# A change to a kernel

A Trainium2 kernel in Tile. Each change is traced through the code before it is run; then its result is given, and at the end why.

## The inputs

From the reference program:

~~~python
D_MODEL = 1024
BATCH = 1
SEQ = 256
DEPTH = 2
CTX_LEN = 256
GRID_W = 64
HEAD_DIM = 64
ROPE_BASE = 10000.0
EPS = 1e-6
CHUNK = 128
D_RET = D_MODEL // 2
D_MLSTM = D_MODEL // 2
H_RET = D_RET // HEAD_DIM
H_MLSTM = D_MLSTM // HEAD_DIM
CONV_W = 3
AB_IN = 4 * D_RET + 4 * D_MLSTM + 4 * H_MLSTM
AB_SPLITS = tuple(int(s) for s in np.cumsum([D_RET] * 4 + [D_MLSTM] * 4))
H_ATTN = D_MODEL // HEAD_DIM
H_KV = 4
GQA_G = H_ATTN // H_KV
WINDOW = 128
BLK = 128
ATTN_IN = D_MODEL + 2 * H_KV * HEAD_DIM
D_FF = ((8 * D_MODEL // 3 + 255) // 256) * 256
N_MIXERS = 2
N_LAYERS_A = (DEPTH + 1) // 2
N_LAYERS_B = DEPTH // 2
N_MOD = 6
MLA_HEADS = 16
Q_LORA = 512
KV_LORA = 256
QK_NOPE = 64
QK_ROPE = 32
V_HEAD = 64
ROPE_THETA = 10000.0
Q_BLOCK = 128
MASK_VALUE = -1e30
GDN_HEADS = 8
GDN_DK = 128
GDN_DV = 128
CONV_K = 4
CHUNK_2 = 64
D_FF_2 = 2816
N_EXPERTS = 8
TOP_K = 2
D_FF_EXPERT = 1408
MLA_IN = Q_LORA + KV_LORA + QK_ROPE
_drawn_inputs = setup_inputs
def setup_inputs(seed=0):
    out = dict(first_inputs(seed))
    for name, value in second_inputs(seed + 1).items():
        if name != "x":
            out[name + "_2"] = value
    return out
def setup_inputs(seed=0):
    import zlib
    import numpy as np
    out = dict(_drawn_inputs(seed))
    spreads = {}
    factors = {'norm_w': 3.653,
     'ret_norm_w': 6.27,
     'mlstm_conv_b': 8.0,
     'mlstm_norm_w': 8.0,
     'attn_q_norm_w': 8.0,
     'attn_k_norm_w': 8.0,
     'attn_sink': 8.0,
     'norm_mix_2': 2.932,
     'mla_q_norm_2': 7.936,
     'mla_kv_norm_2': 3.218,
     'gdn_out_norm_2': 10.787,
     'norm_ffn_2': 8.0}
    for name, (base, spread) in spreads.items():
        noise = np.random.default_rng([zlib.crc32(name.encode()), seed]).standard_normal(out[name].shape)
        drawn = base * np.exp(spread * noise) if base else spread * noise
        out[name] = __import__('jax').numpy.asarray(drawn.astype(out[name].dtype))
    for name, factor in factors.items():
        out[name] = (out[name] * factor).astype(out[name].dtype)
    return out
~~~

## The kernel

This version passes the check below. Parts that the changes do not touch are left out, as marked.

~~~python
import itertools
import math
from contextlib import ExitStack
import numpy as np
import concourse.bass as bass
import concourse.tile as tile
from concourse import mybir
F32 = mybir.dt.float32
FR = mybir.dt.float32r
I32 = mybir.dt.int32
U32 = mybir.dt.uint32
AF = mybir.ActivationFunctionType
# ... lines 13 to 15 left out
P = 128
D = 1024
# ... lines 18 to 138 left out
def weight_order(where, part):
    n = lambda pack: range(len(where[pack]))
    down = lambda pack: [(pack, i, where[pack][i][1] // D) for i in n(pack)]
    up = lambda pack, k=4: [(pack, i, k) for i in n(pack)]
# ... lines 143 to 164 left out
def host_consts():
# ... lines 166 to 173 left out
    inv = (f(10000.0) ** (-np.arange(16, dtype=f) / f(16))).astype(f)
# ... lines 175 to 230 left out
class Route:
# ... lines 232 to 269 left out
        vec = k.nc.vector
# ... lines 271 to 275 left out
        vec.scalar_tensor_tensor(out=lg, in0=self.logits[b], scalar=self.job.r[b], in1=self.br, op0=ALU.mult, op1=ALU.add)
# ... lines 277 to 285 left out
        vec.tensor_tensor(out=sel[:, b], in0=one1, in1=one2, op=ALU.add)
        self.two[b] = one1, one2, m1, m2
    def soften(self, b):
        k = self.k
        gp = k.nc.gpsimd
        one1, one2, m1, m2 = self.two[b]
        w1, w2 = k.tiny(1), k.tiny(1)
        gp.tensor_tensor(out=w2, in0=m2, in1=m1, op=ALU.subtract)
        gp.tensor_tensor(out=w2, in0=k.e, in1=w2, op=ALU.pow)
        gp.tensor_scalar(w1, w2, 1.0, None, ALU.add)
        gp.tensor_tensor(out=w1, in0=w1, in1=k.minus, op=ALU.pow)
        gp.tensor_tensor(out=w2, in0=w2, in1=w1, op=ALU.mult)
        gp.tensor_scalar(one1, one1, w1, None, ALU.mult)
        gp.tensor_scalar(one2, one2, w2, None, ALU.mult)
        gp.tensor_tensor(out=self.wt[:, b], in0=one1, in1=one2, op=ALU.add)
# ... lines 301 to 335 left out
        vec, pe = k.nc.vector, k.nc.tensor
# ... lines 337 to 341 left out
        vec.tensor_reduce(out=cnt, in_=pn, axis=AX.X, op=ALU.max)
# ... lines 343 to 356 left out
        self.hi, self.lo, self.f, self.room = [None] * n, [None] * n, {}, None
# ... lines 358 to 396 left out
class Kern:
# ... lines 398 to 421 left out
    def t(self, pool, shape, tag, dt=F32, bufs=1):
        return pool.tile(shape, dt, tag=tag, name=self.uid(tag), bufs=bufs)
# ... lines 424 to 437 left out
    def col(self, name, i=0, n=1):
        g, at, _ = self.where["cols"][name]
        return self.grp[g][:, at + i:at + i + n]
    def raw(self, pack, i, c0, c1):
        o, w = self.where[pack][i]
        if self.loan and self.at + len(self.ready) >= self.loan[0]:
            t = self.loan.pop()()
# ... lines 445 to 451 left out
    def split(self, src, hi, lo):
        self.first = self.nc.scalar.copy(hi, src)
        return self.nc.vector.tensor_tensor(out=lo, in0=src, in1=hi.bitcast(F32), op=ALU.subtract)
    def wk(self, pack, i, k, lo=0, hi=None):
        n = self.where[pack][i][1] // k
        step = max(1, 1024 // n)
        for k0 in range(lo, hi or k, step):
# ... lines 459 to 461 left out
            now = self.ready.pop(0)
            for c in range(now[0].shape[1] // n):
                yield [z[:, c * n:c * n + n] for z in now]
    def ahead(self, n):
        while len(self.ready) < n and self.at + len(self.ready) < len(self.order):
# ... lines 467 to 473 left out
            lo = self.t(pool, [P, 1024], "wlo", FR, bufs=bufs)[:, :w]
            self.split(r, hi, lo)
            self.ready.append((hi, lo))
    def take(self, ws):
        self.look = 0
        ws = list(ws)
# ... lines 480 to 486 left out
    def fill(self, n=1):
        for _ in range(n):
            while self.filler:
                try:
                    self.loaded = next(self.filler[0])
                    if not self.loaded:
                        break
                except StopIteration:
                    self.filler.pop(0)
    def prefill(self):
        if self.filler and self.filler[0] in self.adas and not self.loaded:
            self.loaded = next(self.filler[0], None)
    def fill_all(self):
        while self.filler:
            self.fill()
    def pipe(self, gens, lag=1, fill=0, newest=False, side=(), until=1000, last=iter(())):
        gens, live, r = list(gens), [], 0
        while gens or live:
            if gens and r % lag == 0:
                live.append(gens.pop(0))
            elif not gens:
                next(last, None)
            for g in (reversed(list(live)) if newest else list(live)):
                try:
                    next(g)
                except StopIteration:
                    live.remove(g)
            while side and next(side[0], 1):
                side.pop(0)
            if r < until or not gens:
                self.fill(fill)
# ... lines 518 to 524 left out
        vec = self.nc.gpsimd
# ... lines 526 to 548 left out
    def head_r(self, xs, H, dim, mult, eps):
        n = len(xs)
        v = self.tiny(n * H)
        for i, x in enumerate(xs):
            sq = self.w512(H * dim).rearrange("p (h e) -> p h e", h=H)
            self.nc.scalar.activation(sq, x, AF.Square)
            self.nc.vector.tensor_reduce(out=v[:, H * i:H * i + H], in_=sq, axis=AX.X, op=ALU.add)
# ... lines 556 to 559 left out
        vec = self.nc.vector
        c = _log1p_coeffs()
        vec.tensor_scalar(p, e, c[-1], c[-2], ALU.mult, ALU.add)
        vec.tensor_tensor(out=p, in0=p, in1=e, op=ALU.mult)
# ... lines 564 to 591 left out
    def mod(self, l, pieces, m, *a):
        g = (self.ada if l else self.ada0)(l, pieces, m, *a)
        self.adas.append(g)
        self.filler.append(g)
    def ada0(self, l, halves, m, eager=False):
        nc = self.nc
        late = None
        for pc, h in halves:
# ... lines 600 to 622 left out
            if gate:
                t = self.w512()
                nc.scalar.copy(t, pa)
# ... lines 626 to 628 left out
            else:
                acc = two[:, 0].bitcast(F32)
                nc.scalar.copy(acc, pa)
# ... lines 632 to 638 left out
    def ada(self, l, pieces, m):
        nc = self.nc
        cs = [self.t(self.small, [P, 2, 512], "acc").rearrange("p a n -> p (a n)")]
        if l == 1:
            cs.append(self.t(self.gate, [P, D], "g", bufs=4))
# ... lines 644 to 670 left out
    def gates(self, m):
        nc = self.nc
        for pc in (2, 5):
            hi, lo = (self.t(self.small, [P, 8], z, FR) for z in ("ghi", "glo"))
            self.split(m[pc][:, :, 0], hi, lo)
            g = m[pc, 0] = self.t(self.gate, [P, D], "g", bufs=4)
            for h in range(2):
                pg = self.ps()
                for j in range(4):
                    k = 4 * h + j
                    for z in (hi, lo):
                        nc.tensor.matmul(pg[:, P * j:P * j + P], z[:, k:k + 1].to_broadcast([P, P]), self.idr,
                                         start=j == 0 and z is hi, stop=j == 3 and z is lo)
                nc.scalar.copy(g[:, 512 * h:512 * h + 512], pg)
                yield
    def ada_out(self, pc, h, acc, m):
        nc = self.nc
        if pc in (2, 5):
            for v in range(2):
# ... lines 690 to 692 left out
                nc.scalar.copy(m[pc, v][:, 512 * h:512 * h + 512], pg)
# ... lines 694 to 706 left out
    def parts(self):
        if not self.hl:
            self.hl = [self.t(self.hp, [P, 2, 8, P], n, FR) for n in ("hi", "lo")]
        return self.hl
    def norm_h(self, job):
        job.tiles = self.parts()
        for z, t in zip((job.hi, job.lo), job.tiles):
# ... lines 714 to 717 left out
    def xT(self, s, g, A, B, v, hi=None, lo=None):
# ... lines 719 to 724 left out
        for j in range(4):
            c = 4 * g + j
            a, bb = A[:, c, v:v + 1], B[:, c, v:v + 1]
            if j % 2:
                nc.scalar.activation(f[:, j], pt[:, P * j:P * j + P], AF.Identity, bias=bb, scale=a)
                if hi is not None:
                    last = self.split(f[:, j - 1:j + 1], hi[:, c - 1:c + 1], lo[:, c - 1:c + 1])
# ... lines 732 to 743 left out
    def lead(self, a, pack, begun, pool=None):
# ... lines 745 to 747 left out
        begun += [[], ws, [[self.ps() for _ in range(2)]]]
        for k in range(8 - TAIL):
            look, self.look = self.look, LOOK if pool else 0
            begun[0].append(next(ws))
# ... lines 752 to 754 left out
    def down(self, a, KC, pack, gate, job, early, pool, first=None, begun=None):
# ... lines 756 to 758 left out
        else:
            acc = [[self.ps() for _ in range(2)]]
            kn = [w // D for _, w in self.where[pack]]
            ws = (w for i, n in enumerate(kn) for w in self.wk(pack, i, n))
        acc.append([self.ps() for _ in range(2)])
# ... lines 764 to 769 left out
        else:
            for k in range(KC - TAIL):
                w = next(ws)
# ... lines 773 to 776 left out
                if k in AF2:
                    self.fill()
            self.fill_all()
        last = list(enumerate(self.take(ws), KC - TAIL))
# ... lines 781 to 799 left out
    def ffn(self, mods, pack, job, nxt):
        nc = self.nc
        with ExitStack() as es:
            pool = self.pool(es, "ffn")
            job.pool = pool
            h = job.hi, job.lo
# ... lines 806 to 816 left out
            a = [self.w512(256) for _ in range(2)]
# ... lines 818 to 820 left out
            for j in range(2, 22):
# ... lines 822 to 832 left out
                if j % 5:
                    self.fill()
            job = self.norm(2, nxt[1], nxt[0])
            self.norm_h(job)
            self.down([[z[:, b] for b in range(2)] for z in (ahi, alo)], 22, pack + "_out", mods[5, 0], job, {(1, 21): lambda: job.run(0, job.DONE)}, pool)
            return job
    def proj(self, h, pack, i0, n, blks, job=None, fill=0):
        acc = [self.ps()[:, :n] for _ in blks]
        ws = (w for i in range(2) for w in self.wk(pack, i0 + i, 4))
        mm = lambda a, b, k, w: self.mm3(a, [z[b][:, k] for z in h], w, k == 0, k == 7)
        if job:
            ws = self.take(ws)
            if fill:
                self.prefill()
            for a, b in zip(acc, blks):
                job.run(b, job.DONE)
                if b == 1:
                    self.fill(fill)
# ... lines 851 to 857 left out
    def ffn0(self, mods, job, nxt):
# ... lines 859 to 861 left out
        with ExitStack() as es:
# ... lines 863 to 865 left out
            for fh in range(2):
                for j in range(11 * fh, 11 * fh + 11):
                    if j < len(job.begun):
                        acc = self.ffn0_feat(j, 1, job.begun[j])
                    else:
                        acc = [self.ps() for _ in range(2)]
# ... lines 872 to 879 left out
                    self.fill()
                for n in range(2):
                    acc = [self.ps() for _ in range(4)]
                    ws = (w for i, (_, kn) in enumerate(FF0_SPLITS) for w in self.wk("ffn0_out", i_out + i, kn))
# ... lines 884 to 886 left out
                    for k in range(4 if fh and n else 11):
                        w = next(ws)
                        for b in range(4):
                            mm(b, k, w)
                        if k % 3 == 2:
                            self.fill()
# ... lines 893 to 902 left out
    def ffn0_feat(self, j, half, begun=None):
        acc, ws = begun or ([self.ps() for _ in range(2)], self.take(self.wk("ffn0_in", j, 8)))
# ... lines 905 to 910 left out
    def ffn0_begin(self, job):
        job.begun = []
        for j in range(2):
            job.begun.append(self.ffn0_feat(j, 0))
            if j == 0:
                job.run(3, job.DONE)
    def mixer0(self, mods):
        nc = self.nc
        vec, act, pe = nc.vector, nc.scalar, nc.tensor
        names = (("x", 0), ("x", 1), ("ctx", 0), ("ctx", 1))
        with ExitStack() as es:
# ... lines 922 to 926 left out
            with ExitStack() as es2:
                hp = self.pool(es2, "l0h")
                hi = self.t(hp, [P, 8, 512], "h_hi", FR)
                lo = self.t(hp, [P, 8, 512], "h_lo", FR)
# ... lines 931 to 935 left out
                self.fill()
# ... lines 937 to 941 left out
                for b, x in enumerate(xn):
                    vec.tensor_scalar(x, x, self.rms(x, D, junk[:, b % 2]), None, ALU.mult)
                    for g in range(2):
# ... lines 945 to 948 left out
                        (vec.tensor_copy if g else act.copy)(xT[:, 4 * g:4 * g + 4, P * b:P * b + P], pt)
                self.fill()
                def modulate(cs):
                    A, B = mods[1], mods[0]
                    for c in cs:
# ... lines 954 to 957 left out
                        self.split(f, hi[:, c], lo[:, c])
                modulate(range(4))
                begun = []
                for i in range(FIRST):
                    self.look = int(i < FIRST - 1)
                    with self.tc.issue_after(self.moded.ins) if i else ExitStack():
                        begun.append([acc for _, acc in self.feat((hi, lo), AB_ORDER[i], None, 0, 4, {2: self.fill_all} if i == 2 else {})])
                    if i < 2:
                        self.fill()
# ... lines 967 to 970 left out
                with ExitStack() as es3:
                    gates = self.retention((hi, lo), keep, qkv, self.pool(es3, "l0r"), gt, mix[0], begun)
                with ExitStack() as es3:
                    rows = self.mlstm_rows(*gates, keep, self.pool(es3, "l0g"))
                    q, k, v = self.mlstm_in((hi, lo), qkv, rows[-1])
            with ExitStack() as es2:
# ... lines 977 to 980 left out
                part = lambda m, hg: self.mixer0_part(m, hg, mix, gt, keep, oh, ol)
                self.mod(0, both(2, 4, 3, 5), mods)
                side = [part(0, 0), part(0, 1)]
                with ExitStack() as es3:
                    self.mlstm(q, k, v, rows, mix[1], self.pool(es3, "l0m"), side, lambda: side.append(part(1, 0)))
# ... lines 986 to 994 left out
                return self.mixer0_out(mods, oh, ol, itertools.chain(*side, part(1, 1)), room)
    def norm4(self, A, B, room):
        job = self.norm(4, A, B)
        for b in range(4):
            job.hi[b], job.lo[b] = (z[:, :, P * b:P * b + P] for z in self.h4)
# ... lines 1000 to 1011 left out
    def feat(self, h, i, acc=None, lo=0, hi=8, side={}):
        acc = acc or [self.ps() for _ in range(2)]
        for k, w in enumerate(self.wk("ab_in", i, 8, lo, hi), lo):
            side.get(k, int)()
# ... lines 1016 to 1018 left out
    def tok_v(self, h, base, dst):
        h = [[z[:, :, P * b:P * b + P] for b in range(4)] for z in h]
        for b, acc in enumerate(self.proj(h, "ab_in", base, 512, range(4))):
            self.nc.scalar.copy(dst[:, b, :, 0:64], acc.rearrange("p (h e) -> p h e", h=8))
    def stack(self, qk, i, room, kl):
# ... lines 1024 to 1027 left out
        for z, src in ((q2, q), (k2, k)):
            nc.scalar.copy(z[own], src)
        nc.vector.tensor_tensor(out=q2[other], in0=q, in1=q2[own].bitcast(F32), op=ALU.subtract)
        nc.scalar.copy(k2[other], k)
# ... lines 1032 to 1037 left out
    def retention(self, h, keep, qkv, hp, gt, mix, begun):
        nc = self.nc
        vec, act, pe = nc.vector, nc.scalar, nc.tensor
# ... lines 1041 to 1049 left out
        for name, base in (("q", 0), ("k", 2)):
            dst = self.t(qkv, [P, 4, 512], name)
            qk.append(dst)
            for j in range(2):
                i = base + j
                for u, acc in self.feat(h, i, begun[i], 4) if i < FIRST else self.feat(h, i):
                    d = dst[:, 2 * j + u]
                    act.copy(d, acc)
                    turned.append(lambda d=d: turn(d))
                    if len(turned) > 2:
                        turned.pop(0)()
# ... lines 1061 to 1065 left out
        def tables(hd):
            lgf, lgb = self.col("lg", hd), self.col("lg", 8 + hd)
            T = self.t(hp, [P, 2, 384], "rT", bufs=2)
# ... lines 1069 to 1082 left out
        def pair(pr):
            kl = self.t(hp, [P, 512], "kl", FR, bufs=2)
            room = [self.t(self.gate, [P, 2, 512], "g", FR, bufs=4) for _ in range(2)]
            st = []
            for i in range(2):
# ... lines 1088 to 1091 left out
                near = self.t(hp, [P, 512], "rst", bufs=4)
                far = self.t(self.wp, [P, 1024], "raw", bufs=RAW_BUFS)
                st.append([near[:, :256], near[:, 256:], far[:, :512], far[:, 512:]])
# ... lines 1095 to 1115 left out
            act.copy(o, pO)
# ... lines 1117 to 1120 left out
            act.copy(mix[:, :, 2 * pr:2 * pr + 2].rearrange("p b h e -> p b (h e)"), pt)
# ... lines 1122 to 1133 left out
        self.filler.append(others())
        self.pipe((pair(pr) for pr in range(4)), lag=1, fill=2, newest=True)
# ... lines 1136 to 1143 left out
    def mlstm_in(self, h, qkv, turn):
        vec, act = self.nc.vector, self.nc.scalar
        qk = []
        for ci, name in enumerate(("q", "k")):
            dst = self.t(qkv, [P, 4, 512], name)
            qk.append(dst)
# ... lines 1150 to 1167 left out
    def mlstm_rows(self, gi, gf, keep, gp):
        nc = self.nc
        vec, act, pe = nc.vector, nc.scalar, nc.tensor
        row = lambda tag: self.t(gp, [64, 512], tag)
# ... lines 1172 to 1175 left out
        vec.scalar_tensor_tensor(out=gf, in0=gf, scalar=0.0, in1=l1p, op0=ALU.min, op1=ALU.subtract)
# ... lines 1177 to 1180 left out
        def scan(dst, d0, d1, op0, op1):
            f = lambda z, s: z[0:8, s]
            L, C = slice(0, 256), slice(256, 512)
            vec.tensor_tensor_scan(out=f(dst, C), data0=f(d0, C), data1=f(d1, C), initial=0.0, op0=op0, op1=op1)
            vec.tensor_tensor_scan(out=f(dst, L), data0=f(d0, L), data1=f(d1, L), initial=dst[0:8, 511:512],
# ... lines 1186 to 1190 left out
        vec.tensor_tensor(out=a_, in0=gi, in1=b_, op=ALU.subtract)
        scan(mx, a_, a_, ALU.max, ALU.max)
        m_ = row("ge")
        vec.tensor_tensor(out=m_, in0=b_, in1=mx, op=ALU.add)
# ... lines 1195 to 1198 left out
        def turn():
            for src, dst in ((a_, aT), (m_, eT)):
# ... lines 1201 to 1203 left out
                if src is a_:
                    act.copy(dst, pt)
# ... lines 1206 to 1209 left out
    def mlstm(self, q_, k_, mv, rows, mix, mp, side, half):
        nc = self.nc
        vec, act, pe, gp = nc.vector, nc.scalar, nc.tensor, nc.gpsimd
        mxh, mxl, aT, eT, nT, _ = rows
# ... lines 1214 to 1218 left out
        def weights(hd, dr):
# ... lines 1220 to 1227 left out
            for s in ORDER[dr]:
                for lo, hi in PIECES[dr][s]:
                    act.activation(W[:, at:at + hi - lo], pM[:, lo:hi], AF.Exp, bias=aT[:, s, rw:rw + 1], scale=-1.0)
                    out.append((at, s, lo, hi))
                    at += hi - lo
# ... lines 1233 to 1237 left out
            gp.affine_select(out=own, in_=own, pattern=[[0, 4], [sg, P]], compare_op=ALU.is_ge, fill=0.0,
                             base=0, channel_multiplier=-sg)
            yield W, out
        def weigh(W, pieces, p01, pS):
            blk = {(b, b): P * b for b in range(4)}
            for at, s, lo, hi in pieces:
                w = W[:, at:at + hi - lo]
                vec.scalar_tensor_tensor(out=w, in0=pS[s][:, lo:hi], scalar=0.125, in1=w, op0=ALU.mult, op1=ALU.mult)
                for b in range(lo // P, hi // P):
                    blk[s, b] = at + P * b - lo
# ... lines 1248 to 1279 left out
        for r in range(10):
# ... lines 1281 to 1283 left out
            for w in new:
                next(w)
            for dr in range(2):
                if new:
                    W.setdefault(r, []).append(next(new[dr]))
# ... lines 1289 to 1292 left out
            for _ in range(2):
                while side and next(side[0], 1):
                    side.pop(0)
            if r in MF:
                self.fill()
    def mixer0_part(self, m, hg, mix, gt, keep, oh, ol):
        nc = self.nc
        x4 = mix[m][:, :, 4 * hg:4 * hg + 4]
        v = self.tiny(16)
        v4 = v.rearrange("p (b h) -> p b h", b=4)
        for u in (slice(0, 2), slice(2, 4)):
            sq = self.w512().rearrange("p (b h e) -> p b h e", b=2, h=4)
            nc.scalar.activation(sq, x4[:, u], AF.Square)
            nc.vector.tensor_reduce(out=v4[:, u], in_=sq, axis=AX.X, op=ALU.add)
# ... lines 1307 to 1313 left out
        for cc in (2 * hg, 2 * hg + 1):
# ... lines 1315 to 1325 left out
    def mixer0_out(self, mods, oh, ol, side, room):
        next(side, None)
        xs = [self.x[:, 0], self.x[:, 1], self.cx[:, 0], self.cx[:, 1]]
        for n in range(2):
            acc = [self.ps() for _ in range(4)]
# ... lines 1331 to 1335 left out
            for k, w in enumerate(ws):
                for b in range(4):
                    mm(b, k, w)
                    next(side, None)
                if k == 4:
                    for _ in side:
                        pass
# ... lines 1343 to 1349 left out
    def attn1(self, mods, job):
        nc = self.nc
        vec, act, pe, gp = nc.vector, nc.scalar, nc.tensor, nc.gpsimd
        with ExitStack() as es:
# ... lines 1354 to 1359 left out
            def tables():
                cos, sin = (self.col(n, 0, 64).rearrange("p (b j) -> p b j", b=2) for n in ("cos_tok", "sin_tok"))
                for name, scale in (("qn", 0.125), ("kn", 1.0)):
                    C = self.t(pool, [P, 2, 2, 32], "C" + name)
# ... lines 1364 to 1370 left out
            def rope(x, out, name, b, H):
                C, S = tab[name]
# ... lines 1373 to 1378 left out
            h = job.hi, job.lo
# ... lines 1380 to 1382 left out
            hp, kp = self.pool(es2, "ath"), self.pool(es3, "atk")
            qT = self.t(pool, [P, 16, 256], "qT", FR)
            kT, kl = (self.t(pool, [P, 4, 512], n, FR) for n in ("kT", "kl"))
            def keys():
# ... lines 1387 to 1389 left out
                for b in range(4):
                    act.copy(v[:, b], accs[b][:, 256:])
                k3 = [z[:, :256].rearrange("p (h e) -> p h e", h=4) for z in accs]
                r = [z for u in range(2) for z in self.head_r(k3[2 * u:2 * u + 2], 4, 64, 1.0 / 64, EPS)]
                for b in range(4):
                    kn = self.w512(256).rearrange("p (h e) -> p h e", h=4)
                    vec.tensor_tensor(out=kn, in0=k3[b], in1=r[b].unsqueeze(2).to_broadcast([P, 4, 64]), op=ALU.mult)
                    kd.append(self.t(kp, [P, 4, 2, 64], "kd", bufs=4))
# ... lines 1398 to 1402 left out
                    act.copy(kd[b][:, :, 1], kd[b][:, :, 0])
# ... lines 1404 to 1409 left out
            def queries(n):
# ... lines 1411 to 1414 left out
                qs = [self.t(hp, [P, 8, 2, 64], "qn", FR, bufs=2) for _ in range(2)]
# ... lines 1416 to 1421 left out
                for b in range(2):
                    for g in range(2):
# ... lines 1424 to 1427 left out
                        act.copy(qT[:, 8 * n + 4 * g:8 * n + 4 * g + 4, P * b:P * b + P], pt)
            first, q0, q1 = keys(), queries(0), queries(1)
            next(first)
            self.fill()
            next(q0)
            next(first, None)
            es3.close()
            self.fill()
            next(q1)
            next(q0, None)
            self.fill()
            self.h4s.close()
            self.hp = self.pool(self.es, "hp", right=False)
# ... lines 1441 to 1443 left out
            act.copy(mask, self.col("win_mask", 0, 256))
            nsink = self.t(pool, [P, 16], "nsink")
            gp.tensor_scalar(nsink, self.col("sink", 0, 16), -1.0, None, ALU.mult)
            def unit(b, pr, e, g2, PT, po):
# ... lines 1448 to 1451 left out
                for i in range(2):
# ... lines 1453 to 1457 left out
                    vec.tensor_reduce(out=mx[:, i:i + 1], in_=z, axis=AX.X, op=ALU.max)
                    pS.append(z)
# ... lines 1460 to 1464 left out
                for i in range(2):
                    p = self.t(pool, [P, 512], "pexp", bufs=4)
                    act.activation(p, pS[i], AF.Exp, bias=mx[:, i:i + 1], scale=r[:, i:i + 1], accum_out=den[:, i:i + 1])
                    px.append(p)
# ... lines 1469 to 1475 left out
                for i in range(2):
# ... lines 1477 to 1479 left out
                    act.copy(PT[:, :, 2 * g2 + i], pt)
# ... lines 1481 to 1483 left out
                if e == 0:
                    po.append(self.ps())
# ... lines 1486 to 1501 left out
            self.pipe(units(), fill=1, newest=True, side=[q1], last=lead)
            for _ in lead:
                pass
# ... lines 1505 to 1508 left out
            self.down(a, 8, "attn_out", mods[2, 0], job, {(1, 4): lambda: job.run(0, job.DONE)}, self.pool(es, "wx"), None, begun)
            self.tmp = self.small, 4
            return job
    def mla(self, mods, job):
        nc = self.nc
        vec, act, pe, gp = nc.vector, nc.scalar, nc.tensor, nc.gpsimd
        H = 16
        scale = 96 ** -0.5
        with ExitStack() as es:
# ... lines 1518 to 1522 left out
            C = self.t(pool, [P, 2, 2, 16], "C")
# ... lines 1524 to 1556 left out
            hp = self.pool(es3, "mlah")
            job.room = lambda b: self.t(hp, [P, H, 96], "cat0").rearrange("p h e -> p (h e)")[:, :D]
            h = job.hi, job.lo
            def latent(i0, dim, n, w, out):
# ... lines 1561 to 1565 left out
                for b in range(2):
                    if n > dim:
                        act.copy(kr[:, b], acc[b][:, dim:])
# ... lines 1569 to 1571 left out
                    ss.append(s)
# ... lines 1573 to 1584 left out
            kr = self.t(hp, [P, 2, 32], "kr")
            kvl, ql = ([self.t(hp, [P, kc, 256], f"l{kc}{i}", FR) for i in range(2)] for kc in (2, 4))
            cat = [self.t(hp, [P, H, 96], f"cat{b}") for b in range(2)]
            def cat_T(b, dst):
                for g in range(4):
# ... lines 1590 to 1592 left out
                    act.copy(dst[:, 4 * g:4 * g + 4, P * b:P * b + P], pt[0:96])
                    yield
            self.pipe([latent(0, 256, 288, "mla_kvn", kvl), latent(2, 512, 512, "mla_qn", ql)], fill=1, newest=True)
            def kv_up(n):
                w = list(self.wk("mla_kvb", n, 2))
                for b in range(2):
                    for hf in range(2):
# ... lines 1600 to 1603 left out
                        if n == 0:
                            act.copy(cat[b][:, 8 * hf:8 * hf + 8, 0:64], acc.rearrange("p (h e) -> p h e", h=8))
                        else:
                            done = act.copy(v[:, b, 512 * hf:512 * hf + 512], acc)
                if n:
                    self.table(AF.Exp, done)
                if n == 0:
                    for b in range(2):
                        rk = self.t(hp, [P, 32], "rk", bufs=2)
                        rope(kr[:, b:b + 1], b, 1, rk.unsqueeze(1))
                        gp.tensor_copy(cat[b][:, :, 64:96], rk.unsqueeze(1).to_broadcast([P, H, 32]))
                yield
                if n == 0:
                    for b in range(2):
                        for _ in cat_T(b, kT):
                            pass
            self.pipe([kv_up(0), kv_up(1)], fill=1, newest=True)
            cat = [self.t(hp, [P, H, 96], f"cat{b}") for b in range(2)]
            for n in range(3):
                w = list(self.wk("mla_qb", n, 4))
                for b in range(2):
# ... lines 1625 to 1627 left out
                    act.copy(cat[b].rearrange("p h e -> p (h e)")[:, 512 * n:512 * n + 512], acc)
            for b in range(2):
                rope(cat[b][:, :, 64:96], b, H, cat[b][:, :, 64:96])
            self.fill()
            for _ in cat_T(0, qT):
                pass
            oh, ol = self.parts()
            mask = self.t(hp, [P, P], "mask", FR)
            act.copy(mask, self.col("causal", 0, P))
            room = lambda n, tag: self.t(hp, [P, n, 512], tag)
            pexp, pT = ([t[:, i] for t in z for i in range(t.shape[1])] for z in (
                [room(2, f"l4{i}") for i in range(2)], [room(3, "cat0"), room(1, "l20")]))
            def unit(b, c):
# ... lines 1641 to 1647 left out
                vec.tensor_reduce(out=mx, in_=pS, axis=AX.X, op=ALU.max)
# ... lines 1649 to 1664 left out
                act.copy(PT, pt)
# ... lines 1666 to 1675 left out
            self.pipe((unit(b, c) for b in range(2) for c in range(8)), fill=1, newest=True,
                      side=[cat_T(1, qT)], last=lead)
            for _ in lead:
                pass
# ... lines 1680 to 1683 left out
            self.down(a, 8, "mla_out", mods[2, 0], job, {(1, 4): lambda: job.run(0, job.DONE)}, self.pool(es, "wx"), None, begun)
            self.tmp = self.small, 4
            return job
    def gdn(self, mods, job):
        nc = self.nc
        vec, act, pe, gp = nc.vector, nc.scalar, nc.tensor, nc.gpsimd
        H = 8
        with ExitStack() as es:
# ... lines 1692 to 1699 left out
            kt, vb, kT = (self.t(pool, [P, 2, H, P], n) for n in ("kt", "vb", "kT"))
            kqT = self.t(pool, [P, H, 2, 2, P], "kqT")
            LS = self.t(pool, [P, 2, H, 2, P], "LS")
            groups = [(b, h0) for h0 in (0, 4) for b in range(2)]
            bc4 = lambda z: z.unsqueeze(2).to_broadcast([P, 4, P])
            bcm = lambda z: z.unsqueeze(1).to_broadcast([P, 4, P])
            h4of = lambda pt: pt.rearrange("p (h t) -> p h t", h=4)
            def four(f, h0):
                p = h4of(self.ps())
# ... lines 1709 to 1715 stand in the diff
                pg = h4of(self.ps())
                for i in range(4):
                    pe.matmul(pg[:, i], g[:, b, h0 + i:h0 + i + 1].to_broadcast([P, P]), tri, start=True, stop=True)
                for i in range(4):
                    hd = h0 + i
                    vec.tensor_scalar(LS[:, b, hd, 1], pg[:, i], gc[:, b, hd:hd + 1], 0.0, ALU.subtract, ALU.min)
            def small(b, h0):
                t = kqT[:, h0:h0 + 4, b, 0]
                return t[:, :, :64], t[:, :, 64:], wide[:, b, h0:h0 + 4]
            def within(b, h0):
                h4 = slice(h0, h0 + 4)
                L = LS[:, b, h4, 0]
                pp = four(lambda h: (kT[:, b, h], kqT[:, h, b, 0]), h0)
                vec.tensor_tensor(out=L, in0=pp, in1=LS[:, b, h4, 1], op=ALU.mult)
                bc = lambda name: self.col(name, 0, 64).unsqueeze(1).to_broadcast([P, 4, 64])
                x, z, _ = small(b, h0)
                for s in (up, down):
                    gp.tensor_tensor(out=z[s], in0=L[s, :, s], in1=bc("lvl1T")[s], op=ALU.mult)
                vec.tensor_tensor(out=z, in0=bc("ident64"), in1=z, op=ALU.subtract)
                vec.transpose(out=x, in_=z)
            def attend(b, h0):
                S = LS[:, b, h0:h0 + 4, 1]
                pp = four(lambda h: (kT[:, b, h], kqT[:, h, b, 1]), h0)
                vec.tensor_tensor(out=S, in0=pp, in1=S, op=ALU.mult)
            def blocks(f):
                p = h4of(self.ps())[:, :, :32]
                for q in (up, down):
# ... lines 1743 to 1745 left out
            def level(lv, b, h0):
                s = 2 << lv
                x, z, w = small(b, h0)
                L = LS[:, b, h0:h0 + 4, 0]
                first = lambda t: t.rearrange("p h (n u s) -> p h n u s", u=2, s=s)[:, :, :, 0]
                half = lambda t: t.rearrange("p h (n s) -> p h n s", s=s)
                if lv < 5:
                    act.activation(w, blocks(lambda i, q: (L[q, i, q], first(x)[q, i])), AF.Copy, scale=-1.0)
                    yield
                    p = blocks(lambda i, q: (z[q, i], w[q, i]))
                if lv < 4:
                    mask = self.col("lvl", 32 * lv, 32).unsqueeze(1).to_broadcast([P, 4, 32])
                    vec.copy_predicated(first(x), half(mask).bitcast(I32), half(p))
                    yield
                    vec.transpose(out=z, in_=x)
                elif lv == 4:
                    pz = h4of(self.ps())[:, :, :32]
                    for q in (0, 64):
                        for i in range(4):
                            pe.matmul(pz[q:q + 32, i], w[q:q + 64, i], z[q:q + 64, i, 32:], start=True, stop=True)
# ... lines 1766 to 1776 stand in the diff
                    act.activation(w, p[down], AF.Copy, scale=-1.0)
                    yield
# ... lines 1779 to 1807 stand in the diff
                h = job.hi, job.lo
                h2 = job.tiles
                ab = self.t(hp, [P, 2, 2, H], "ab")
                zo = 0
                for n, z0 in enumerate((696, 0, 348)):
                    zn = (328, 348, 348)[n]
                    w = self.where["gdn_z"][2 * n][1] // 4
                    for b, acc in enumerate(self.proj(h, "gdn_z", 2 * n, w, range(2), job if n == 0 else None)):
                        act.activation(sz[:, b, z0:z0 + zn], acc[:, :zn], AF.Silu)
                        if n == 0:
                            act.copy(ab[:, b], acc[:, zn:zn + 16].rearrange("p (a h) -> p a h", a=2))
                act.activation(beta, ab[:, :, 0], AF.Sigmoid)
                a, e, l = (self.t(hp, [P, 2, H], n) for n in ("ga", "ge", "gl"))
# ... lines 1821 to 1827 left out
                act.activation(ea, self.col("a_log", 0, H), AF.Exp)
                vec.scalar_tensor_tensor(out=g, in0=a, scalar=-1.0, in1=bc(ea), op0=ALU.mult, op1=ALU.mult)
                pc = self.ps()[:, :32].rearrange("p (a b h) -> p a b h", a=2, b=2)
                for b in range(2):
                    pe.matmul(pc[:, 0, b], tri, g[:, b], start=True, stop=True)
                    pe.matmul(pc[:, 1, b], ones, g[:, b], start=True, stop=True)
                vec.tensor_copy(gc, pc[:, 0])
                vec.tensor_tensor(out=ek, in0=pc[:, 1], in1=gc, op=ALU.subtract)
                act.activation(ek, ek, AF.Exp)
# ... lines 1837 to 1842 stand in the diff
                        accs = [self.ps()[:, :256] for _ in range(2)]
                        for k, w in enumerate(self.wk("gdn_in", i, 8)):
# ... lines 1845 to 1850 stand in the diff
                            cw = lambda tap: self.col("gconv_w", 24 * tap + c)
                            y = self.t(hp, [P, 256], "cv", bufs=2)
                            act.activation(y, acc, AF.Copy, scale=cw(3))
                            for sh in (1, 2, 3):
                                vec.scalar_tensor_tensor(out=y[:, sh:], in0=acc[:, :256 - sh], scalar=cw(3 - sh),
                                                         in1=y[:, sh:], op0=ALU.mult, op1=ALU.add)
                            f = self.t(hp, [P, 256], "fT", bufs=6)
                            act.activation(f, y, AF.Silu)
                            fT.append(f)
                        yield
                    h4 = slice(4 * hg, 4 * hg + 4)
                    back, keys = [], []
                    for b in range(2):
# ... lines 1864 to 1866 left out
                        if typ == 2:
# ... lines 1868 to 1870 left out
                        if typ == 1:
                            vec.tensor_tensor(out=kt[:, b, h4], in0=pt, in1=bc4(r), op=ALU.mult)
                            kb = h4of(self.t(hp, [P, 512], "kb", bufs=2))
                            gp.tensor_tensor(out=kb, in0=kt[:, b, h4], in1=bc4(beta[:, b, h4]), op=ALU.mult)
                            back += [(kt[:, b, h4], kT[:, b, h4]), (kb, kqT[:, h4, b, 0])]
                            keys.append((b, h4))
                        else:
                            vec.tensor_scalar(r, r, P ** -0.5, None, ALU.mult)
                            q = h4of(self.t(hp, [P, 512], "kb", bufs=2))
                            vec.tensor_tensor(out=q, in0=pt, in1=bc4(r), op=ALU.mult)
                            back.append((q, kqT[:, h4, b, 1]))
                    yield
                    for src, dst in back:
                        pt = h4of(self.ps())
                        for i in range(4):
                            pe.transpose(pt[:, i], src[:, i], self.ident)
# ... lines 1887 to 1907 stand in the diff
            wT = {h0: X[1, h0] for h0 in (0, 4)}
            def solve(b, h0):
                h4 = slice(h0, h0 + 4)
                z = Z[b, h0]
                act.copy(vb[:, b, h4], four(lambda h: (z[:, h - h0], vb[:, b, h]), h0))
                if b:
                    act.copy(wT[h0], four(lambda h: (kt[:, b, h], z[:, h - h0]), h0))
            def first(h0):
                h4 = slice(h0, h0 + 4)
                act.copy(S1[:, h4], four(lambda h: (kt[:, 0, h], vb[:, 0, h]), h0))
                vec.tensor_copy(o[0, h0], four(lambda h: (LS[:, 0, h, 1], vb[:, 0, h]), h0))
            def second():
# ... lines 1920 to 1926 left out
                for h0, h4 in halves:
                    po = four(lambda h: (LS[:, 1, h, 1], vb[:, 1, h]), h0)
                    vec.tensor_tensor(out=o[1, h0], in0=o[1, h0], in1=po, op=ALU.add)
            def scaled(b):
                rs = self.head_r([o[b, 0], o[b, 4]], 4, P, 1.0 / P, EPS)
                for h0, r in zip((0, 4), rs):
                    z = h4of(sz[:, b, P * h0:P * h0 + 512])
                    gp.tensor_tensor(out=z, in0=z, in1=bc4(r), op=ALU.mult)
# ... lines 1935 to 1943 left out
            for b, h0 in sorted(groups):
# ... lines 1945 to 1958 left out
            for _ in self.lead(a, "gdn_out", begun, wx):
                pass
            self.down(a, 8, "gdn_out", mods[2, 0], job,
# ... lines 1962 to 1977 left out
    def experts(self, rnd, mods, route, pool):
        nc = self.nc
        vec, act, pe, gp = nc.vector, nc.scalar, nc.tensor, nc.gpsimd
# ... lines 1981 to 1987 left out
        def flush():
            while late:
                late.pop(0)()
        def gather(pr, steps=None):
# ... lines 1992 to 2016 left out
            if steps:
                px = [bank() for _ in range(4)]
# ... lines 2019 to 2037 left out
            for i in range(2):
# ... lines 2039 to 2043 left out
                act.copy(GT, pt[:, :256])
# ... lines 2045 to 2048 left out
                act.copy(ws, pw)
                back.append((GT, ws))
        def expert(e):
# ... lines 2052 to 2060 left out
            for j in range(6):
# ... lines 2062 to 2071 left out
                late.append(lambda j=j, a=a, cn=n // 256: turn(j, a, cn))
                self.fill()
            acc = [self.ps() for _ in range(2)]
            kn = [w // D for _, w in self.where[f"moe_out{e}"]]
# ... lines 2076 to 2088 left out
            def scatter():
# ... lines 2090 to 2095 left out
                for b in range(2):
                    for hf in range(2):
# ... lines 2098 to 2101 left out
                        self.resid(self.x[:, b], gate, hf, po, None if e == 7 else gp)
# ... lines 2103 to 2107 left out
            if e % 2:
                late.append(scatter)
        got, ys = {}, {}
        self.filler.append(gather(0, steps))
        while 0 not in got:
            self.fill()
        for e in range(8):
            if e % 2 == 0 and e < 6:
                self.filler.append(gather(e // 2 + 1))
# ... lines 2117 to 2122 left out
    def final(self, y, fn):
        job = self.norm(2, None, None)
        def half(b, h):
# ... lines 2126 to 2128 left out
            last = eng.tensor_tensor(out=y[:, b, s], in0=self.x[:, b, s], in1=fn[:, s], op=ALU.mult)
# ... lines 2130 to 2142 left out
    def main(self, out):
# ... lines 2144 to 2148 left out
        for l, mixer in enumerate((self.mixer0, self.attn1, self.mla, self.gdn)):
            job = mixer(m, job) if l else mixer(m)
            self.fill_all()
            if l < 3:
# ... lines 2153 to 2156 left out
                self.filler.append(self.gates(m))
# ... lines 2158 to 2172 left out
~~~

## The check

Each version is built for the chip and then run in the instruction-level simulator with its race detector on. The run must end, and the outputs must be finite and agree with the reference within bounds. A version can fail by a data race, a semaphore race, a deadlock, NaN or inf, wrong values, a read of memory that it has not written, or a refusal by the build. The simulator fills memory that was never written with NaN and refuses most reads of bytes that still belong to an earlier tile. Tile gives a tile its slot at its first write; tiles of one tag take their slots in the order in which the code first writes them, while other ready work may be reordered; a deadlock over slots is found when the kernel is built.

## Change 1, to the kernel above

~~~diff
--- before.py
+++ after.py
@@ -1709,7 +1709,6 @@
                 for i in range(4):
                     pe.matmul(p[:, i], *f(h0 + i), start=True, stop=True)
                 return p
-            Z, X = {}, {}
             up, down = slice(0, 64), slice(64, P)
             wide = self.t(pool, [P, 2, H, 32], "wide")
             def decay(b, h0):
@@ -1766,11 +1765,8 @@
                     vec.tensor_copy(x[32:64, :, :32], p[32:64])
                     for q in (0, 64):
                         vec.tensor_copy(z[q:q + 32, :, 32:], pz[q:q + 32])
-                    yield
-                    act.copy(Z[b, h0][up, :, up], z[up])
-                    vec.tensor_copy(Z[b, h0][down, :, down], z[down])
                 else:
-                    w = X[b, h0][down, :, :64]
+                    w = L[down, :, up]
                     p = h4of(self.ps())[:, :, :64]
                     for i in range(4):
                         pe.matmul(p[down, i], L[up, i, down], x[up, i], start=True, stop=True)
@@ -1779,29 +1775,36 @@
                     p = h4of(self.ps())[:, :, :64]
                     for i in range(4):
                         pe.matmul(p[up, i], w[:, i], z[down, i], start=True, stop=True)
-                    vec.tensor_copy(Z[b, h0][up, :, down], p[up])
-            def levels(lv):
-                live = [level(lv, b, h0) for b, h0 in groups]
-                while live:
-                    for g_ in list(live):
-                        if next(g_, 1):
-                            live.remove(g_)
-            def inverse():
+                    vec.tensor_copy(L[up, :, down], p[up])
+                    gp.memset(w, 0.0)
+                    act.copy(L[up, :, up], z[up])
+                    vec.tensor_copy(L[down, :, down], z[down])
+            def decays():
                 for b, h0 in groups:
                     decay(b, h0)
-                    yield
+                    if h0 == 0 or b == 0:
+                        yield
                 Dt = LS[:, :, :, 1].rearrange("p b h t -> p (b h) t")
                 act.activation(Dt, Dt, AF.Exp)
                 gp.affine_select(out=Dt, in_=Dt, pattern=[[0, 16], [1, P]], compare_op=ALU.is_ge, fill=0.0, base=0,
                                  channel_multiplier=-1)
-                for b, h0 in groups:
+            def inverse(h0):
+                for b in range(2):
                     within(b, h0)
-                    if b:
-                        yield
-                        yield
-                for lv in range(4):
-                    levels(lv)
                     yield
+                for lv in range(6):
+                    live = [level(lv, b, h0) for b in range(2)]
+                    while live:
+                        for g_ in list(live):
+                            if next(g_, 1):
+                                live.remove(g_)
+                            yield
+            running = []
+            def drip():
+                if running:
+                    r_ = running.pop(0)
+                    if not next(r_, 1):
+                        running.append(r_)
             with ExitStack() as es2:
                 hp = self.pool(es2, "gdh")
                 job.room = lambda b: kt[:, 0].rearrange("p h t -> p (h t)")
@@ -1837,6 +1840,8 @@
                 act.activation(egc, gc, AF.Exp)
                 vec.tensor_tensor(out=be, in0=beta, in1=egc, op=ALU.mult)
                 def feats(typ, hg):
+                    if typ == 2:
+                        running.append(inverse(4 * hg))
                     fT = []
                     for j in range(2):
                         i = 4 * typ + 2 * hg + j
@@ -1845,6 +1850,7 @@
                             for u in range(2):
                                 self.mm3(accs[u], [z[:, P * u:P * u + P] for z in w], [z[:, :, k] for z in h2],
                                          k == 0, k == 7)
+                            drip()
                         for u in range(2):
                             acc = accs[u]
                             c = 2 * i + u
@@ -1887,21 +1893,17 @@
                         act.copy(dst, pt)
                     for b, h4 in keys:
                         gp.tensor_tensor(out=kt[:, b, h4], in0=kt[:, b, h4], in1=bc4((ek, be)[b][:, b, h4]), op=ALU.mult)
-                inv = inverse()
                 self.pipe((feats(typ, hg) for typ in (1, 2, 0) for hg in range(2)), lag=2, fill=1, until=8, newest=True,
-                          side=[inv])
-                for _ in inv:
-                    pass
+                          side=[decays()])
+            while running:
+                drip()
+            for b, h0 in groups:
+                attend(b, h0)
+            self.fill()
             self.hl = None
-            Zt, Xt = (self.t(self.hp, [P, 2, 8, P], n) for n in ("lo", "hi"))
-            gp.memset(Zt[down, :, :, up], 0.0)
-            for b, h0 in groups:
-                Z[b, h0], X[b, h0] = Zt[:, b, h0:h0 + 4], Xt[:, b, h0:h0 + 4]
-            for lv in (4, 5):
-                levels(lv)
-                for b in range(2):
-                    attend(b, 4 * (lv - 4))
-                self.fill()
+            Xt = self.t(self.hp, [P, 2, 8, P], "hi")
+            X = {(b, h0): Xt[:, b, h0:h0 + 4] for b, h0 in groups}
+            Z = {(b, h0): LS[:, b, h0:h0 + 4, 0] for b, h0 in groups}
             pool = self.pool(gd2, "gd3")
             S1 = self.t(pool, [P, H, P], "S1")
             o = {(b, h0): self.t(pool, [P, 4, P], "o", bufs=2) if b else X[b, h0] for b, h0 in groups}
~~~

### Trace

1. The diff, hunk by hunk.
 - a: drops `Z, X = {}, {}` ahead of `up`, `down`, `wide`.
 - b: in `level`, removes the lv 4 tail (yield and two copies to `Z`). At lv 5, `w` moves from `X[b, h0][down, :, :64]` to `L[down, :, up]`.
 - c: the lv 5 result goes to `L[up, :, down]`, then `gp.memset(w, 0.0)` and two copies of `z` into L's diagonal blocks. `levels` and the old `inverse` become `decays()`, `inverse(h0)`, `running` and `drip`.
 - d: `feats` with typ 2 appends an `inverse`.
 - e: `drip()` after every k of the matmul loop (PSUM tiles from `ps()`).
 - f: the pipe's side is `decays()`; then draining, four `attend`s, one `fill` instead of two, and only tag "hi" taken. `Z` is now a view of `LS[..., 0]`.

2. Names (hunks a, f). `level` read `Z` and `X`; does it still? Its new lines use only `L`, `x`, `z`, `w`, `p`. `solve`, `wT` and `o` come after the new dict comprehensions, which build all four keys of `groups`. `Zt` has no printed reader left. Lines 1920 to 1926, 1935 to 1943 and 1945 to 1958 are left out, so a use there cannot be checked.

3. Pipe timing (c, d, f). `feats` yields after j=0, after j=1 and after the normalising part, and ends after the transposes: four calls. With lag 2 the starts are r=0 (1,0), r=2 (1,1), r=4 (2,0), r=6 (2,1), r=8 (0,0), r=10 (0,1).
 - r=0..3: (1,0) makes its four calls; the fourth, at r=3, writes `kT[:, b, h4]` and `kqT[:, h4, b, 0]` for heads 0 to 3.
 - r=2..5: (1,1) does the same for heads 4 to 7, ending at r=5.
 
 Sides run after the generators, one step a round. `decays` yields after (0,0), (1,0), (0,4), since `h0 == 0 or b == 0`; after (1,4) it runs on. So r=0, 1, 2 do one decay each and r=3 does the last one plus `Exp` and `affine_select`, then it is popped.

4. Does `inverse(0)` read before its writers are traced? It is appended at r=4, where the newest generator runs first, and its first drip comes after the k=0 matmuls. `within(0, 0)` reads `kT`, `kqT` of heads 0 to 3 (r=3) and `LS[..., 1]` (r=3). Both are written. At r=6 `inverse(4)` is appended; heads 4 to 7 were written at r=5. Both margins are one round, and both hold on every run because the order is fixed Python order.

5. Drip mechanics. `drip` pops the head, steps it, and appends it again if `next(r_, 1)` gives None. Yields are bare, so a live generator returns and a finished one gives 1 and is dropped. It is called inside a `feats` generator but steps only `inverse` objects, so no generator re-enters itself. In typ 1 `running` is empty. Typ 2 and 0 give at least 16 drips per call chain (8 k, 2 j), and `while running: drip()` finishes any rest. That rest uses `kqT`, `LS`, `wide` from `pool`, not the closed `hp`.

6. PSUM (e). Two `accs` banks are open across eight k; drips take further banks. Could a slot cycle form? The accs are first written by `mm3` at k=0, before that drip. In `level`, every `blocks` result is consumed before the next yield: `act.activation(w, blocks(...))` then yield; `p` consumed by `copy_predicated` then yield; at lv 4 `p` and `pz` are both copied out in the same step; at lv 5 each `p` is read before its yield. So no drip holds a bank across a step and at most two are added to the two accs. Nothing in a drip waits on an acc, and the accs wait on nothing later than themselves. Other banks' `start=True` cannot disturb the accs: the Trainium skill (PSUM page) states that first_mm clears bits only in the bank and quadrants it writes.

7. lv 5's scratch `w = L[down, :, up]`. What does it hold, and does anyone need it? `affine_select` keeps t - p >= 0, so partitions 64 to 127 with t below 64 are 0, and `within` multiplies by that. Diagonal blocks only are read for lv 0 to 4 through `L[q, i, q]`; lv 5 reads `L[up, i, down]`. So the lower left is free. First trip, b=0, h0=0: `p[down]` = matmul of `L[up, i, down]` and `x[up, i]`, M=64, output partitions 64 to 127; `act` negates it into `w`, shape [64, 4, 64], matching. After the yield, `w[:, i]` with `z[down, i]` gives `p[up]`. Both operands start at partition 64.

8. Overwrites at lv 5. `vec.tensor_copy(L[up, :, down], p[up])` destroys a block read by the first matmul; its order follows through `w` and `p`. `gp.memset(w, 0.0)` must follow the PE read of `w`. Both are accesses to one tracked tile, LS, with the write traced later, so the dependency is generated. Pool touches SBUF only, which is legal. `z[up]` [64, 4, 64] fits `L[up, :, up]`, and `z[down]` fits `L[down, :, down]`; all copies are lane-aligned on partitions 0 to 63 or 64 to 127.

9. Is the Z built the same? Old: diagonal from z after lv 4, upper right from p, lower left memset 0. New: diagonal from z, which lv 5 does not write; upper right from p; lower left zeroed after its use as scratch. Every byte of `LS[:, b, h0:h0+4, 0]` is defined. The shape `[P, 4, P]` per group gives `z[:, h - h0]` as a contiguous 128 columns, in F32 as `LS` defaults.

10. Cross traffic on `kqT`. x and z live in `kqT[:, h, b, 0]`; `within` reads that through `four` before writing z. Queries write index 1 only. (1,1)'s late calls at r=4 and 5 touch heads 4 to 7 while `inverse(0)` is on 0 to 3. `wide` is per group, so two alternating inverses do not share scratch.

11. `attend` moved. It overwrites `LS[..., 1]`, read by `within` earlier; the drain comes first, and queries ended with the pipe at r=13. `first` and `second` read it afterwards. Sound.

12. "hi"/"lo" tags. `self.hl = None` then one "hi" tile, waiting for the last h2 read inside `feats`. "lo" is not taken until the next `parts()`. SBUF does not grow. `o[0, h0]` and `wT` write Xt before reading it, as `act.copy(wT[h0], ...)` and `vec.tensor_copy(o[0, h0], ...)` show.

13. One fill fewer. Could `mods[2, 0]` be missing at `down`? `gates` needs few steps, and the pipe still gives fills at r=0 to 7 and 10 to 13, plus one. What precedes `gates` in the filler is left out; the printed lines show no shortfall.

14. Forecast: no fault met. The riskiest new access is the inverse's read of `kT`/`kqT` at r=4, closed by the transposes that end at r=3; next is lv 5's scratch in L, closed by the mask's zeros and the memset. A pass is expected, with the left-out fill and weight-order lines as the remaining doubt.

Verdict before the run: it passes the check (chance of passing: 84 in 100).

### Result

The version passed the check.

## Why change 1 passed

A near version produced NaN or inf:

~~~text
NonfiniteError: dt.float32@hi_2733_15179_set:[[2048, 128], [1, 512]]_acted has 1796 nonfinite elements, 2.740478515625%
~~~

From that version to this one:

~~~diff
--- before.py
+++ after.py
@@ -1783,5 +1783,6 @@
                 for b, h0 in groups:
                     decay(b, h0)
-                    yield
+                    if h0 == 0 or b == 0:
+                        yield
                 Dt = LS[:, :, :, 1].rearrange("p b h t -> p (b h) t")
                 act.activation(Dt, Dt, AF.Exp)
~~~

The likeliest place to break was the first read of the decay table. `inverse(0)` is appended at round 4, when `feats` for typ 2, hg 0 starts. Its first two `drip()` calls run `within(0, 0)` and `within(1, 0)`, which multiply by `LS[:, b, h4, 1]`. Side generators run after the feature generators in each round. With `if h0 == 0 or b == 0:` the group (1, 4) does not yield, so its decay, the `Exp` and the `affine_select` all run at round 3.

The near version yields after all four groups, in rounds 0 to 3. Its `Exp` and mask would come in round 4's side step, after eight drips. Both `within` calls of h0 = 0 then take raw, unmasked log differences. Tile orders accesses as the code issues them, so this is a wrong value, not a race.

The message names a `hi` tile with 2048 elements per partition and a 512-wide view: 1796 of 65536. That fits `Xt` and a four-head view such as `wT[0]` or `o[0, 0]`. The view's offset and the first overflowing instruction are not printed, so the path is likely, not shown. `inverse(4)` starts at round 6, after the `Exp` in both versions. The deciding rule comes from the code: generator order in `pipe`.

On a chip. No chip run of this version is shown, and a pass in the simulator leaves that open.

The trace in hindsight. The forecast was right. Steps 3 and 4 decided it: the last decay with `Exp` and `affine_select` at round 3, and the first `within` at round 4. Step 14 names the `kT`/`kqT` read as the riskiest access; the near version shows the `LS[..., 1]` read with the same one-round margin, which step 4 had closed. Steps 2, 12 and 13 rested partly on left-out lines: uses of `Zt`, the next taking of "lo", and what precedes `gates` in the filler. The pass settles those doubts for this program in the simulator.

To carry over. When work moves from after a generator pipe into its stages, count the round and the order within it for the last producer and the first consumer, since one added yield can put a table's final `Exp` and mask after its first read.
